# A change to a kernel

A Trainium2 kernel in raw Bass. Each change is traced through the code before it is run; then its result is given, and at the end why.

## The inputs

From the reference program:

~~~python
D_MODEL = 2048
BATCH = 1
SEQ = 256
DEPTH = 1
DEC_BATCH = 8
DEC_SEQ = 4
PAST_LEN = 2048
PAGE_SIZE = 128
CONV_WIDTH = D_MODEL // 2
CONV_K = 3
POOL_WIDTH = D_MODEL // 2
POOL_WINDOWS = (2, 4, 8, 16)
N_POOL_GROUPS = 4
POOL_GROUP = POOL_WIDTH // N_POOL_GROUPS
POOL_STATE = 15
CHUNK = 128
GMLP_WIDTH = D_MODEL // 2
GMLP_HEAD = 128
GMLP_HEADS = GMLP_WIDTH // GMLP_HEAD
N_BRANCH = 3
IN_COLS = 3 * CONV_WIDTH + POOL_WIDTH + 2 * GMLP_WIDTH + N_BRANCH * D_MODEL
N_GROUPS_MOE = 4
EXP_PER_GROUP = 4
N_EXPERTS = N_GROUPS_MOE * EXP_PER_GROUP
TOP_K = 2
D_FF_EXPERT = D_MODEL // 4
EPS = 1e-6
kernel_name = 'hybrid_conv_pool_gmlp_hmoe_step'
_drawn_inputs = setup_inputs
def setup_inputs(seed: int = 0) -> dict:
    key = jax.random.key(seed)
    ks = jax.random.split(key, 32)
    f32 = jnp.float32
    def nrm(k, shape, scale=1.0):
        return jax.random.normal(k, shape, f32) * scale
    D = D_MODEL
    return {
        'x_prompt': nrm(ks[0], (BATCH, SEQ, D)),
        'x_sample': nrm(ks[1], (DEC_BATCH, DEC_SEQ, D)),
        'c_prompt': nrm(ks[2], (BATCH, D)),
        'c_sample': nrm(ks[3], (DEC_BATCH, D)),
        'state_conv': nrm(ks[4], (DEPTH, DEC_BATCH, CONV_K - 1, CONV_WIDTH)),
        'state_pool': nrm(ks[5], (DEPTH, DEC_BATCH, POOL_STATE, POOL_WIDTH)),
        'w_ada': nrm(ks[6], (DEPTH, D, 6 * D), 0.2 * D ** -0.5),
        'b_ada': nrm(ks[7], (DEPTH, 6 * D), 0.01),
        'g_norm1': 1.0 + nrm(ks[8], (DEPTH, D), 0.05),
        'w_in': nrm(ks[9], (DEPTH, D, IN_COLS), D ** -0.5),
        'conv_w': nrm(ks[10], (DEPTH, CONV_K, CONV_WIDTH), CONV_K ** -0.5),
        'pool_w': nrm(ks[11], (DEPTH, N_POOL_GROUPS, POOL_GROUP, POOL_GROUP), POOL_GROUP ** -0.5),
        'pool_scale': 1.0 + nrm(ks[12], (DEPTH, POOL_WIDTH), 0.1),
        'g_v': 1.0 + nrm(ks[13], (DEPTH, GMLP_WIDTH), 0.05),
        'w_s': nrm(ks[14], (DEPTH, GMLP_HEADS, CHUNK, CHUNK), CHUNK ** -0.5),
        'b_s': 1.0 + nrm(ks[15], (DEPTH, GMLP_HEADS, CHUNK), 0.1),
        'w_br': nrm(ks[16], (DEPTH, N_BRANCH, CONV_WIDTH, D), CONV_WIDTH ** -0.5),
        'w_o': nrm(ks[17], (DEPTH, D, D), D ** -0.5),
        'g_norm2': 1.0 + nrm(ks[18], (DEPTH, D), 0.05),
        'w_rg': nrm(ks[19], (DEPTH, D, N_GROUPS_MOE), D ** -0.5),
        'b_rg': nrm(ks[20], (DEPTH, N_GROUPS_MOE), 0.01),
        'w_re': nrm(ks[21], (DEPTH, D, N_EXPERTS), D ** -0.5),
        'b_re': nrm(ks[22], (DEPTH, N_EXPERTS), 0.01),
        'w_gate': nrm(ks[23], (DEPTH, N_EXPERTS, D, D_FF_EXPERT), D ** -0.5),
        'w_up': nrm(ks[24], (DEPTH, N_EXPERTS, D, D_FF_EXPERT), D ** -0.5),
        'w_down': nrm(ks[25], (DEPTH, N_EXPERTS, D_FF_EXPERT, D), D_FF_EXPERT ** -0.5),
        'g_final': 1.0 + nrm(ks[26], (D,), 0.05),
    }
def setup_inputs(seed=0):
    import zlib
    import numpy as np
    out = dict(_drawn_inputs(seed))
    spreads = {}
    factors = {'b_ada': 2.971,
     'pool_scale': 4.403,
     'b_s': 4.389,
     'g_norm2': 4.323,
     'b_rg': 8.0,
     'b_re': 8.0}
    for name, (base, spread) in spreads.items():
        noise = np.random.default_rng([zlib.crc32(name.encode()), seed]).standard_normal(out[name].shape)
        drawn = base * np.exp(spread * noise) if base else spread * noise
        out[name] = __import__('jax').numpy.asarray(drawn.astype(out[name].dtype))
    for name, factor in factors.items():
        out[name] = (out[name] * factor).astype(out[name].dtype)
    return out
~~~

## The kernel

This version passes the check below. Parts that the changes do not touch are left out, as marked.

~~~python
from contextlib import ExitStack
import concourse.bass as bass
from concourse import mybir
from concourse.bass import ds
F32 = mybir.dt.float32
F32R = mybir.dt.float32r
I32 = mybir.dt.int32
ALU = mybir.AluOpType
ACT = mybir.ActivationFunctionType
AX_X = mybir.AxisListType.X
P = 128
D = 2048
KT = D // P
TP = 256
NB, NL = 8, 4
# ... lines 16 to 18 left out
NSEQ = 1 + NB
W = D // 2
WT = W // P
NPAR = 4
PST = 15
HALF = 8
NSPL = 3
NE, EPG, NG = 16, 4, 4
NR = NG + NE
FF = D // 4
FT = FF // P
CAP = 64
# ... lines 31 to 35 left out
ADA1_BLOCKS = 8
ADA_CHUNKS = 4
MIX_TILES = 48
MIX_RING = 6
# ... lines 40 to 45 left out
C_BADA, C_G1, C_G2, C_GF, C_GV, C_PS, C_CW = 0, 96, 112, 128, 144, 152, 160
N_PAR = 184
SH1, SC1, GT1, SH2, SC2, GT2 = (KT * i for i in range(6))
class Tally:
# ... lines 50 to 56 left out
    def link(self, ins):
        ins.then_inc(self.sem, 1)
        self.after()
    def after(self):
        if self.at is None:
# ... lines 62 to 66 left out
def build(nc, x_in, c_in, conv_in, pool_in, par_in, inv_in, w_ada, w_mix, w_gt, w_br, w_o, pool_w, w_s, b_s,
          w_r, b_r, w_gate, w_up, w_down, y_out, conv_out, pool_out, v_out):
    ctx = ExitStack()
    with ctx:
# ... lines 71 to 88 left out
        o_h = o_s + 2 * NSPL * HALF * P * 4 + 2 * KB
# ... lines 90 to 98 left out
        merged, = region(o_m, o_s, ("merged", [P, KT, T], F32))
# ... lines 100 to 110 left out
        wh, wl = region(o_s, o_h, ("wh", [P, NSPL, HALF, P], F32R), ("wl", [P, NSPL, HALF, P], F32R))
        hh, hl = region(o_h, o_y, ("hh", [P, KT, T], F32R), ("hl", [P, KT, T], F32R))
        mh, ml = region(o_h, o_y, ("mh", [P, KT, T], F32R), ("ml", [P, KT, T], F32R))
        proj, = region(o_y, o_p, ("proj", [P, MIX_TILES, T], F32))
        ysp, = region(o_y, o_p, ("ysp", [P, MIX_TILES, T], F32R))
        xa, sq1 = region(o_y, o_p, ("xa", [P, KT, T], F32), ("sq1", [P, KT, T], F32))
# ... lines 117 to 123 left out
        xg, hid, sg = region(o_y + 2 * KT * T * 4, o_p, ("xg", [P, KT, EPG * CAP], F32), ("hid", [P, FT, CAP], F32),
                             ("sg", [P, FT, CAP], F32))
        sT = [sT0, sT1]
        lasting = (
# ... lines 128 to 134 stand in the diff
        o_q = o_p + sum((size(shape) + 31) // 32 * 32 for _, shape, _ in lasting)
        cT, part = region(o_q, o_end, ("cT", [P, KT, 32], F32), ("part", [P, 512], F32))
        o_q2 = o_q + 4 * KB
        a1, a2, v_var, v_rs, v_t = region(
            o_q2, o_end, ("a1", [P, KT, NSEQ], F32), ("a2", [P, KT, NSEQ], F32), ("v_var", [P, T], F32),
# ... lines 140 to 143 left out
        oh, gc, tlo_b = region(o_q, o_end, ("oh", [P, 3, EPG * CAP], F32R), ("gc", [P, 3, EPG, CAP], F32),
# ... lines 145 to 150 left out
        bank = [ctx.enter_context(nc.psum_tensor(f"bank{k}", [P, 512], F32)) for k in range(8)]
# ... lines 152 to 168 left out
        gath_done, tr_done, st_done, scat_done, moe_used = (
            sem(n) for n in ("gath_done", "tr_done", "st_done", "scat_done", "moe_used"))
        sq_ready, std_ready, part_ready, hh_ready, hi_ready = (
            sem(n) for n in ("sq_ready", "std_ready", "part_ready", "hh_ready", "hi_ready"))
        hp_ready = sem("hp_ready")
        tile_saved = sem("tile_saved")
        yb_ready, vtok_a, sig_ready, mh_ready, thi_ready, exp_ready, lgp_ready = (
            sem(n) for n in ("yb_ready", "vtok_a", "sig_ready", "mh_ready", "thi_ready", "exp_ready", "lgp_ready"))
        xg_a, gu_saved, sg_ready, st_ready, ye_a = (
            sem(n) for n in ("xg_a", "gu_saved", "sg_ready", "st_ready", "ye_a"))
        dch, var_ready, mod_ready, h_ready, hl_ready, lo_ready, rs_ready = (
            sem(n) for n in ("dch", "var_ready", "mod_ready", "h_ready", "hl_ready", "lo_ready", "rs_ready"))
        vn_ready, vtok_d, yc_ready, merged_ready, ml_ready, x1_ready, tlo_ready = (
            sem(n) for n in ("vn_ready", "vtok_d", "yc_ready", "merged_ready", "ml_ready", "x1_ready", "tlo_ready"))
        exp_in, mk_ready, rounds_ready, oh_ready, gc_ready, xg_d, hid_ready, ye_d, acc_ready, round_ready, y_ready = (
            sem(n) for n in ("exp_in", "mk_ready", "rounds_ready", "oh_ready", "gc_ready", "xg_d", "hid_ready",
# ... lines 185 to 188 left out
        def mix_unit(it, k):
            if k >= 2 * MIX_RING:
                it, k = it + 1, k - 2 * MIX_RING
            s, h = k // 2, k % 2
            return (mixw[s][:, HALF * h:HALF * (h + 1), :], mix_loaded[s], it * 16 + 16, it * (2 * MIX_RING) + k, k % NSPL)
        def gate_unit(ot, k):
# ... lines 195 to 197 left out
            if k < 6:
                return (mixw[k // 2][:, HALF * (k % 2):HALF * (k % 2 + 1), :], mix_loaded[k // 2],
                        ot * 16 + 16 * (MIX_IT + 1), u, k % NSPL)
            return brw[:, HALF * (k - 6):HALF * (k - 5), :], br_loaded, ot * 16 + 16, u, k % NSPL
        def wo_unit(v, k):
            if k >= 6:
                v, k = v + 1, k - 6
            s, h = k // 2, k % 2
            return (mixw[s][:, HALF * h:HALF * (h + 1), :], mix_loaded[s], v * 16 + 16 * (MIX_IT + KT + 1),
                    v * 6 + (WO_BASE + k), k % NSPL)
        def mix_then_gates(it, k):
            return mix_unit(it, k) if it < MIX_IT - 1 or k < 2 * MIX_RING else gate_unit(0, k - 2 * MIX_RING)
        def gates_then_wo(ot, k):
            return gate_unit(ot, k) if ot < KT - 1 or k < GATE_HALVES else wo_unit(0, k - GATE_HALVES)
        from_one = {"tensor": (ada_sel, tr_done, gath_done, st_done), "scalar": (part_ready, st_ready, ye_a), "vector": (mod_ready, merged_ready, hid_ready, acc_ready, ye_d)}
        def slot_uses(k):
            return 16 * (ADA1_BLOCKS // 2) if k < 8 else 0
        block = ctx.enter_context(nc.Block())
        @block.sync
        def _(sp):
            sp.dma_start(xa[:], x_in).then_inc(x_loaded, 16)
            sp.dma_start(cT[:], c_in).then_inc(c_loaded, 16)
            sp.dma_start(par[:], par_in).then_inc(par_loaded, 16)
# ... lines 221 to 224 left out
            for k in range(8):
                sp.dma_start(ring8[k][:], ada_src(slice(KT * P * (k // 4), KT * P * (k // 4) + 512), k % 4))\
                    .then_inc(slot_loaded[k], 16)
            with sp.Fori(0, 3) as it:
                for k in range(8):
                    sp.wait_ge(ada_used, it * 8 + (k + 1))
                    sp.dma_start(ring8[k][:], ada_src(ds(it * 512 + (512 + KT * P * (k // 4)), 512), k % 4))\
# ... lines 232 to 247 left out
            with sp.Fori(1, MIX_IT) as it:
                for k in range(MIX_RING):
                    sp.wait_ge(lo_ready, it * 12 + (2 * k + 2 - 12))
                    sp.dma_start(mixw[k][:], w_mix[ds(it * MIX_RING + k, 1)].rearrange("a p k c -> p (a k) c"))\
                        .then_inc(mix_loaded[k], 16)
            def gate_load(ot, n, at_value):
                sp.wait_ge(lo_ready, at_value)
                sp.dma_start(mixw[n][:], w_gt[ds(ot * 3 + n, 1)].rearrange("a p k c -> p (a k) c"))\
                    .then_inc(mix_loaded[n], 16)
            def br_load(ot):
                sp.wait_ge(lo_ready, ot * GATE_HALVES + MIX_HALVES)
                sp.dma_start(brw[:], w_br[ds(ot, 1)].rearrange("a p k c -> p (a k) c")).then_inc(br_loaded, 16)
            def ada_load(ot, j):
                sp.wait_ge(ada_used, ot * 4 + (32 + j - 1))
                sp.dma_start(adaw[j % 2][:], ada_src(ds(ot * 512 + ADA1_BLOCKS * 512, 512), j))\
# ... lines 263 to 269 left out
            with sp.Fori(0, KT - 1) as ot:
# ... lines 271 to 279 left out
            def wo_load(v, s):
                sp.wait_ge(lo_ready, v * 6 + (WO_BASE + 2 * s + 2 - 6))
                sp.dma_start(mixw[s][:], w_o[ds(v * 3 + s, 1)].rearrange("a p k c -> p (a k) c"))\
# ... lines 283 to 286 left out
            def expert_load(n, c):
                k = (c + 3) % 12
                e = ds(n, 1)
# ... lines 290 to 299 left out
            sp.wait_ge(merged_ready, KT + 1)
            sp.dma_start(x1[:], x_in).then_inc(x1_loaded, 16)
            sp.wait_ge(ml_ready, 4)
            for c in (3, 4):
                expert_load(0, c)
            with sp.Fori(1, 5) as v:
# ... lines 306 to 312 left out
            with sp.Fori(1, NE) as n:
# ... lines 314 to 317 left out
            rounds = sp.value_load(rnd[0:1, 0:1], min_val=1, max_val=-(-T // CAP))
            with sp.If(rounds > 1):
                with sp.Fori(1, rounds) as r:
                    with sp.Fori(0, NE) as n:
                        for c in range(12):
                            sp.wait_ge(moe_used, r * (12 * NE) + n * 12 + (c + 1 - 12))
# ... lines 324 to 334 left out
        def _(gp):
# ... lines 336 to 350 left out
            gp.iota(w4[:], [[-1, 4]], base=4, channel_multiplier=0, allow_small_or_imprecise_dtypes=True)
            gp.iota(iota[:], [[1, CAP]], base=0, channel_multiplier=0,
# ... lines 353 to 362 left out
            for f in range(WT):
                cg, hc, bg, p_t = (proj[:, 4 * f + k, :] for k in range(4))
                zs = zzs[:, f]
                cw = [par[:, C_CW + 3 * f + k:C_CW + 3 * f + k + 1] for k in range(3)]
# ... lines 367 to 381 left out
                gp.tensor_tensor(yl, bg, yh.bitcast(F32), ALU.subtract).then_inc(ya_ready, 1)
# ... lines 383 to 409 left out
                chain.link(gp.tensor_tensor(p_t[:, 0:TP], mean[:, 16:NPP], pp[:, 16:NPP], ALU.subtract))
                gp.tensor_tensor(p_s, mean_s[:, :, 16:20], ps_[:, :, 16:20], ALU.subtract).then_inc(d_ready, 1)
# ... lines 412 to 417 left out
            for f in range(WT):
# ... lines 419 to 422 left out
                gp.tensor_tensor(ysp[:, 4 * f + 2, :], proj[:, 4 * f + 2, :],
                                 ysp[:, 4 * f + 3, :].bitcast(F32), ALU.subtract).then_inc(ybs_ready, 1)
            gp.wait_ge(v_stored, 16)
            gp.wait_ge(vtr_done, 6)
            for f in range(WT):
# ... lines 428 to 430 left out
                gp.tensor_tensor(ysp[:, 5 * WT + f, :], proj[:, 5 * WT + f, :],
                                 ysp[:, 4 * WT + f, :].bitcast(F32), ALU.subtract).then_inc(ycs_ready, 1)
# ... lines 433 to 439 left out
            gp.wait_ge(ada_sel, ADA1_BLOCKS + KT + 1)
# ... lines 441 to 445 left out
            gp.tensor_tensor(hs, x1[:, :, TP:T], v_rs[:, TP:T].unsqueeze(1).broadcast_to([P, KT, TS]), ALU.mult)\
                .then_inc(hs_ready, 1)
            hs4 = hs.rearrange("p f (b l) -> p f b l", l=NL)
            for k, by in enumerate((a2[:], mod[:, SH2:SH2 + KT, :])):
                gp.wait_ge(hs_ready, k + 1)
                gp.tensor_tensor(hs4, hs4, by[:, :, 1:NSEQ].unsqueeze(3).broadcast_to([P, KT, NB, NL]),
                                 (ALU.mult, ALU.add)[k]).then_inc(hs_ready, 1)
            for u in range(1, 12, 2):
# ... lines 454 to 459 left out
                for f in (0, 256):
                    f0 = 512 * q + f
                    last = gp.tensor_tensor(rest_rows(t_, f0, 256), piece[:, f:f + 256],
                                            thi[0:n, t_, f0:f0 + 256].bitcast(F32), ALU.subtract)
# ... lines 464 to 474 left out
            for f in range(3, KT, 4):
                chain.link(gp.tensor_scalar(h2[:, f, :], x1[:, f, :], par[:, C_GF + f:C_GF + f + 1], 0.0, ALU.mult, ALU.add))
# ... lines 477 to 480 left out
        def _(act):
# ... lines 482 to 485 left out
            def split_hi(unit):
                src, loaded, value, u, b = unit
                act.wait_ge(loaded, value)
                act.wait_ge(w_used, u + 1)
                act.activation(wh[:, b], src, ACT.Copy).then_inc(hi_ready, 1)
# ... lines 491 to 493 left out
            def save_part(n):
                act.wait_ge(ada_used, n * 4 + 4)
                act.wait_ge(ada_sel, n + 1)
                act.activation(part[:], bank[6][:], ACT.Copy).then_inc(part_ready, 1)
            def modulate(x, a, shift, q, n):
                act.wait_ge(h_ready, n)
                for f in (4 * q, 4 * q + 2):
                    last = act.activation(x[:, f, 0:TP], x[:, f, 0:TP], ACT.Identity, scale=a[:, f, 0:1],
                                          bias=mod[:, shift + f, 0:1])
                last.then_inc(hp_ready, 1)
            act.wait_ge(x_loaded, 16)
# ... lines 505 to 513 stand in the diff
            for k in range(NSPL):
                split_hi(mix_unit(0, k))
            def mix_step(it, s, unit):
                split_hi(unit(it, 2 * s + 3))
                act.wait_ge(w_used, it * 12 + (2 * s + 2 + NSPL))
                act.activation(proj[:, ds(it * MIX_RING + s, 1), :].rearrange("p a t -> p (a t)"),
                               bank[s][:, 0:T], ACT.Copy).then_inc(tile_saved, 1)
                split_hi(unit(it, 2 * s + 4))
            with act.Fori(0, MIX_IT - 1) as it:
                for s in range(MIX_RING):
                    mix_step(it, s, mix_unit)
            def save_vtok(u):
# ... lines 526 to 528 left out
                act.activation(vtok[0:n, tt, 512 * half_:512 * half_ + 512], bank[6 + half_][0:n, :], ACT.Copy)\
                    .then_inc(vtok_a, 1)
            for s in range(MIX_RING):
                mix_step(MIX_IT - 1, s, mix_then_gates)
                if s == 0:
                    for f in range(WT):
                        act.wait_ge(pool_mm, f + 1)
                        act.activation(proj[:, 4 * f + 2, :], bank[6 + f % 2][:, 0:T], ACT.Copy,
                                       scale=par[:, C_PS + f:C_PS + f + 1]).then_inc(yb_ready, 1)
                    act.wait_ge(d_ready, WT)
                    for k in range(2):
                        act.wait_ge(pst_stored[k], 16 * WT // 2)
                    act.wait_ge(conv_stored, 16)
                    act.activation(vsq[:], proj[:, 4 * WT:5 * WT, :], ACT.Square).then_inc(sq_ready, 1)
                if s == 1:
# ... lines 544 to 549 stand in the diff
                    act.wait_ge(w_used, ot * GATE_HALVES + (MIX_HALVES + 2 * n + 2 + NSPL))
                    act.wait_ge(merged_ready, ot + 1)
                    act.activation(sig[:, n, :], bank[n][:, 0:T], ACT.Sigmoid).then_inc(sig_ready, 1)
                    split_hi(unit(ot, 2 * n + 4))
                save_part(ot + ADA1_BLOCKS)
                for k in (9, 10, 11):
                    split_hi(unit(ot, k))
# ... lines 557 to 565 stand in the diff
            for k in range(3, 8):
                split_hi(wo_unit(4, k))
            root(3)
            for f in range(KT):
                act.wait_ge(h_ready, 4 + f + 1)
                act.activation(h2[:, f, 0:TP], h2[:, f, 0:TP], ACT.Identity, bias=mod[:, SH2 + f, 0:1])\
                    .then_inc(hp_ready, 1)
            act.wait_ge(logit_sums, 1)
            act.activation(lgp[:], bank[1][:, 0:T], ACT.Copy).then_inc(lgp_ready, 1)
            def take(u):
# ... lines 576 to 579 left out
                if u % 2 == 0:
                    last = act.activation(thi[0:n, t_, 512 * q:512 * q + 512], b[0:n, :], ACT.Copy)
                else:
                    if u >= 5:
                        act.wait_ge(tlp_ready, u - 3)
                    last = act.activation(ye[0:n, 512 * (u // 2 % 2):512 * (u // 2 % 2) + 512], b[0:n, :], ACT.Copy)
# ... lines 586 to 592 left out
            def experts(i):
                for q in range(4):
                    act.wait_ge(gath_done, i * 8 + (2 * q + 1) + 1)
                    act.activation(xg[:, 4 * q:4 * q + 2, :],
                                   bank[4].rearrange("p (a n) -> p a n", a=2) if q % 2 == 0 else
                                   bank[6].rearrange("p (a n) -> p a n", a=2), ACT.Copy).then_inc(xg_a, 1)
                for e in range(EPG):
                    m1 = i * EPG + (e + 1)
                    act.wait_ge(moe_used, m1 * 12 - 4)
                    act.wait_ge(tr_done, i * EPG + e + 1)
                    act.activation(gus[:], bank[0][:], ACT.Copy).then_inc(gu_saved, 1)
                    act.wait_ge(st_done, m1 + 1)
                    act.activation(sT[e % 2][:], bank[0][:, 0:T], ACT.Copy).then_inc(st_ready, 1)
                    act.wait_ge(tr_done, m1 + 1)
                    act.wait_ge(hid_ready, i * EPG + e + 1)
                    act.activation(sg[:], bank[1].rearrange("p (f c) -> p f c", f=FT)[:, :, 0:CAP], ACT.Silu)\
                        .then_inc(sg_ready, 1)
                    act.wait_ge(moe_used, m1 * 12)
                    act.activation(ye[:, 0:512], bank[2][:], ACT.Copy).then_inc(ye_a, 1)
            act.wait_ge(rounds_ready, 1)
            rounds = act.value_load(rnd[0:1, 0:1], min_val=1, max_val=-(-T // CAP))
            with act.Fori(0, rounds) as r:
                with act.Fori(0, NG) as g:
                    experts(r * NG + g)
            for j in range(8):
                act.wait_ge(acc_ready, rounds * (8 * NE) + (j + 2))
# ... lines 619 to 622 left out
        def _(dve):
# ... lines 624 to 627 left out
            def tt(out, a, b, op):
                return dve.tensor_tensor(out, a, b, op)
            def split_lo(unit):
                src, _, _, u, b = unit
                dve.wait_ge(hi_ready, u + 1)
                tt(wl[:, b], src, wh[:, b].bitcast(F32), ALU.subtract).then_inc(lo_ready, 1)
# ... lines 634 to 643 left out
            def seqs(ap):
                return ap[:, 1:NSEQ].unsqueeze(2).broadcast_to([P, NB, NL])
            def save_mod(n, chunk):
                dve.wait_ge(ada_sel, n + 1 + 1)
# ... lines 648 to 657 stand in the diff
                    return ap[:, :, 1:NSEQ].unsqueeze(3).broadcast_to([P, 4, NB, NL])
                xs = x[:, sl, TP:T].rearrange("p f (b l) -> p f b l", l=NL)
                chain.link(tt(xs, xs, seqs4(a[:, sl, :]), ALU.mult))
                for f in (4 * q + 1, 4 * q + 3):
                    dve.tensor_scalar(x[:, f, 0:TP], x[:, f, 0:TP], a[:, f, 0:1], mod[:, shift + f, 0:1], ALU.mult, ALU.add)
                tt(xs, xs, seqs4(mod[:, shift + 4 * q:shift + 4 * q + 4, :]), ALU.add).then_inc(h_ready, 1)
            dve.wait_ge(sums_done, 1)
# ... lines 665 to 682 stand in the diff
                for k in range(3, 15):
                    split_lo(mix_unit(it, k))
            for s in range(MIX_RING):
                for k in (2 * s + 3, 2 * s + 4):
                    split_lo(mix_then_gates(MIX_IT - 1, k))
                if s == 1:
                    dve.wait_ge(sums_done, 2)
                    rsqrt(bank[7][:, 0:T], W, 2)
                    for f in range(WT):
                        v = proj[:, 4 * WT + f, :]
                        dve.scalar_tensor_tensor(v, v, par[:, C_GV + f:C_GV + f + 1], v_rs[:], ALU.mult, ALU.mult)\
# ... lines 694 to 699 left out
            for h in range(WT):
                dve.wait_ge(mix_mm, h + 1)
                b = bank[4 + h % 4]
                u = proj[:, 5 * WT + h, :]
                tt(b[:, 0:TP].rearrange("p (n t) -> p n t", n=2), b[:, 0:TP].rearrange("p (n t) -> p n t", n=2),
                   bs[:, h, :].unsqueeze(1).broadcast_to([P, 2, P]), ALU.add)
# ... lines 706 to 711 stand in the diff
                    split_lo(unit(ot, k))
                br0 = ot * GATE_HALVES + (MIX_HALVES + 6 + NSPL)
                dst = merged[:, ds(ot, 1), :].rearrange("p a t -> p (a t)")
                dve.wait_ge(sig_ready, ot * 3 + (3 + 3))
                dve.wait_ge(w_used, br0 + 1)
                tt(gt[:, 0, :], bank[3][:, 0:T], sig[:, 0, :], ALU.mult)
                split_lo(unit(ot, 10))
                dve.wait_ge(w_used, br0 + 2)
# ... lines 720 to 725 stand in the diff
                tt(dst, dst, gt[:, 0, :], ALU.add).then_inc(merged_ready, 1)
            with dve.Fori(0, KT - 1) as ot:
                chain.loop(ot, 3)
# ... lines 729 to 738 stand in the diff
                dst = x1[:, o1, :].rearrange("p a t -> p (a t)")
                dve.wait_ge(w_used, v * 6 + (WO_BASE + 2 * s + 2 + NSPL))
                dve.scalar_tensor_tensor(dst[:, 0:TP], bank[s][:, 0:TP], gate1[:, 0:1], dst[:, 0:TP], ALU.mult, ALU.add)
                dve.wait_ge(x1_ready, v * 3 + (s + 3))
# ... lines 743 to 745 left out
            with dve.Fori(0, 4) as v:
                chain.loop(v, 3)
                for s in range(3):
                    for k in (2 * s + 3, 2 * s + 4):
                        split_lo(wo_unit(v, k))
                    save_x1(v, s)
            chain.end(4)
            for s in range(3):
                for k in (2 * s + 3, 2 * s + 4)[:1 if s == 2 else 2]:
# ... lines 755 to 761 stand in the diff
            for f in range(KT):
                dve.scalar_tensor_tensor(h2[:, f, 0:TP], x1[:, f, 0:TP], a2[:, f, 0:1], v_rs[:, 0:TP], ALU.mult,
                                         ALU.mult).then_inc(h_ready, 1)
            def rest(u):
# ... lines 766 to 768 left out
                for f in (0, 256):
                    f0 = 512 * q + f
                    last = tt(rest_rows(t_, f0, 256), bank[2 + u % 6][0:n, f:f + 256],
                              thi[0:n, t_, f0:f0 + 256].bitcast(F32), ALU.subtract)
# ... lines 773 to 782 left out
            def wide(ap, n):
                return ap.broadcast_to([P, 3, n])
            def reduce(out, src, op):
                chain.link(dve.tensor_reduce(out, src, AX_X, op))
            def top_of(src, m, eq, one, w):
                reduce(col(m), src, ALU.max)
                chain.link(tt(col(eq, 4), src, wide(col(m), 4), ALU.is_equal))
                chain.link(tt(col(eq, 4), col(eq, 4), w4[:].unsqueeze(1).broadcast_to([P, 3, 4]), ALU.mult))
                reduce(col(w), col(eq, 4), ALU.max)
                chain.link(tt(col(one, 4), col(eq, 4), wide(col(w), 4), ALU.is_equal))
            G_MAX, EQ, OHG, FIRST, SEL, M1, OH1, M2, OH2 = 0, 1, 5, 9, 10, 14, 15, 19, 20
            top_of(lg[:, :, 0:4], G_MAX, EQ, OHG, FIRST)
            chain.link(tt(col(26, 4), lg[:, :, 0:4], wide(col(G_MAX), 4), ALU.subtract))
            by_group = mk[:].rearrange("p t (g j) -> p t g j", g=NG)
            def spread(dst, four):
                dve_ = dst.rearrange("p t (g j) -> p t g j", g=NG)
                return tt(dve_, col(OHG, 4).unsqueeze(3).broadcast_to([P, 3, NG, EPG]),
                          four.unsqueeze(2).broadcast_to([P, 3, NG, EPG]), ALU.mult)
            chain.link(tt(by_group, lg[:, :, 4:20].rearrange("p t (g j) -> p t g j", g=NG),
                          col(OHG, 4).unsqueeze(3).broadcast_to([P, 3, NG, EPG]), ALU.mult))
# ... lines 803 to 806 left out
            tt(col(30), col(M2), col(M1), ALU.subtract).then_inc(exp_in, 1)
# ... lines 808 to 817 left out
            chain.link(tt(col(OH1, 4), col(OH1, 4), col(OH2, 4), ALU.add))
            chain.link(tt(col(OHG, 4), col(OHG, 4), valid[:].unsqueeze(2).broadcast_to([P, 3, 4]), ALU.mult))
            spread(mk[:], col(OH1, 4)).then_inc(mk_ready, 1)
            chain.link(spread(cb[:], col(EQ, 4)))
# ... lines 822 to 830 stand in the diff
            chain.link(dve.tensor_reduce(sc[:, 0, 0:1], sc[:, 0, 8:8 + NE], AX_X, ALU.max))
            chain.link(tt(sc[:, 0, 1:6], sc[:, 0, 0:1].broadcast_to([P, 5]), sc[:, 0, 1:6], ALU.is_gt))
            chain.link(dve.tensor_reduce(sc[:, 0, 6:7], sc[:, 0, 1:6], AX_X, ALU.add))
            dve.tensor_copy(rnd[:, 0:1], sc[:, 0, 6:7]).then_inc(rounds_ready, 1)
            rest(8)
            rest(10)
            def save_scat(j, total):
                dve.wait_ge(scat_done, total + (j + 1))
                b = 4 + 2 * (j % 2)
                for h in range(2):
                    last = tt(smp(scaled[:, j % 2, h, :]), smp(bank[b + h][:, TP:T]), seqs(mod[:, GT2 + 8 * h + j, :]), ALU.mult)
                last.then_inc(dch, 1)
                for h in range(2):
                    f = 8 * h + j
                    dve.scalar_tensor_tensor(x1[:, f, 0:TP], bank[b + h][:, 0:TP], mod[:, GT2 + f, 0:1], x1[:, f, 0:TP],
                                             ALU.mult, ALU.add)
                chain.after()
                tt(x1[:].rearrange("p (h j) t -> p h j t", h=2)[:, :, j, TP:T],
                   x1[:].rearrange("p (h j) t -> p h j t", h=2)[:, :, j, TP:T], scaled[:, j % 2], ALU.add).then_inc(acc_ready, 1)
# ... lines 850 to 859 stand in the diff
                   cb[:, :, four].unsqueeze(3).broadcast_to([P, 3, EPG, CAP]), ALU.mult).then_inc(gc_ready, 1)
                for q in range(4):
                    dve.wait_ge(gath_done, i * 8 + (2 * q + 2) + 1)
                    dve.tensor_copy(xg[:, 4 * q + 2:4 * q + 4, :],
# ... lines 864 to 874 stand in the diff
            rounds = dve.value_load(rnd[0:1, 0:1], min_val=1, max_val=-(-T // CAP))
            with dve.Fori(0, rounds) as r:
                with dve.Fori(0, NG) as g:
                    experts(r * NG + g, g)
                dve.tensor_scalar(rk[:], rk[:], -float(CAP), None, ALU.add).then_inc(round_ready, 1)
                dve.wait_ge(round_ready, r + 1)
            chain.loop(rounds, 8 * EPG * NG)
            for j in range(8):
                save_scat(j, rounds * (8 * NE))
# ... lines 884 to 886 left out
            for q in range(4):
                for f in range(4 * q, 4 * q + 3):
                    last = dve.scalar_tensor_tensor(h2[:, f, :], x1[:, f, :], par[:, C_GF + f:C_GF + f + 1], v_rs[:],
# ... lines 890 to 892 left out
        def _(pe):
# ... lines 894 to 911 left out
            def ada_select(n):
                pe.wait_ge(part_ready, n + 1 + 1)
                pe.wait_ge(mod_ready, n + 1)
                for c in range(4):
                    last = mm(bank[7][:, NSEQ * c:NSEQ * c + NSEQ], part[:, P * c:P * c + P], sel[:, 0:NSEQ], start=True, stop=True)
# ... lines 917 to 920 left out
            with pe.Fori(0, ADA1_BLOCKS // 2) as it:
                for b in range(2):
                    n = it * 2 + b
                    pe.wait_ge(part_ready, n + 1)
                    for j in range(ADA_CHUNKS):
                        ada_chunk(ring8[4 * b + j], j, slot_loaded[4 * b + j], it * 16 + 16)
                    ada_select(n)
            def half(unit, b, hi, lo, first, start, stop):
                _, _, _, u, s = unit
                pe.wait_ge(lo_ready, u + 1)
                for k in range(HALF):
                    out = bank[b][:, 0:T]
                    mm(out, wh[:, s, k, :], hi[:, first + k, :], start=start and k == 0, stop=False)
                    mm(out, wh[:, s, k, :], lo[:, first + k, :], start=False, stop=False)
                    last = mm(out, wl[:, s, k, :], hi[:, first + k, :], start=False, stop=stop and k == HALF - 1)
                last.then_inc(w_used, 1)
            def tile(unit_of, it, k, b, hi, lo):
                half(unit_of(it, k), b, hi, lo, 0, True, False)
                half(unit_of(it, k + 1), b, hi, lo, HALF, False, True)
            def mix_tile(it, s):
                pe.wait_ge(tile_saved, it * MIX_RING + (s + 1))
                pe.wait_ge(hl_ready, 2)
                half(mix_unit(it, 2 * s), s, hh, hl, 0, True, False)
                pe.wait_ge(hl_ready, 4)
                half(mix_unit(it, 2 * s + 1), s, hh, hl, HALF, False, True)
            with pe.Fori(0, MIX_IT - 1) as it:
                for s in range(MIX_RING):
                    mix_tile(it, s)
# ... lines 949 to 989 left out
            def branch(ot, n):
                pe.wait_ge([ya_ready, ybs_ready, ycs_ready][n], [WT, 2 * WT, 2 * WT][n])
                first = ysp[:, 0:4 * WT, :].rearrange("p (f k) t -> p k f t", k=4)
                hi, lo = [(first[:, 0], first[:, 1]), (first[:, 3], first[:, 2]),
                          (ysp[:, 4 * WT:5 * WT, :], ysp[:, 5 * WT:6 * WT, :])][n]
                half(gate_unit(ot, 6 + n), 3 + n, hi, lo, 0, True, True)
            def gates_step(ot):
                for n in range(3):
                    pe.wait_ge(sig_ready, ot * 3 + (n + 1))
                    tile(gate_unit, ot, 2 * n, n, hh, hl)
                    if n == 0:
                        pe.wait_ge(part_ready, ot + ADA1_BLOCKS + 1)
# ... lines 1002 to 1005 left out
                pe.wait_ge(merged_ready, ot + 1)
                for n in range(3):
                    branch(ot, n)
                    if n == 1:
                        ada_select(ot + ADA1_BLOCKS)
# ... lines 1011 to 1021 stand in the diff
            mm(bank[0][:, 0:T], ones[:], sqs[:], start=True, stop=True).then_inc(sums_done, 1)
            def logits(q):
                for c in range(4):
# ... lines 1025 to 1050 left out
            marks = mk[:].rearrange("p t e -> p (t e)")
            mm(bank[1][:, 0:3 * NE], tri[:], marks, start=True, stop=False)
            mm(bank[1][:, NE:3 * NE].rearrange("p (t e) -> p t e", e=NE), ones[:],
               mk[:, 0:1, :].broadcast_to([P, 2, NE]), start=False, stop=False)
            mm(bank[1][:, 2 * NE:3 * NE], ones[:], mk[:, 1, :], start=False, stop=True)
            mm(bank[1][:, 64:64 + 3 * NE], ones[:], marks, start=True, stop=True).then_inc(rank_done, 1)
            def scatter(j, e_before, total):
                b = 4 + 2 * (j % 2)
                pe.wait_ge(acc_ready, total + max(j - 1, 0) + 1)
                for h in range(2):
                    rows = slice(64 * h, 64 * h + 64)
                    last = mm(bank[b + h][:, 0:T], ye[rows, P * j:P * j + P], sT[e_before % 2][rows, :], start=True,
                              stop=True, tile_position=(64 * h, 0))
                last.then_inc(scat_done, 1)
            def experts(i):
                pe.wait_ge(oh_ready, i + 1)
                pe.wait_ge(acc_ready, i * (8 * EPG) + 1)
                for dp in range(8):
                    b = [4, 5, 6, 7][dp % 4]
                    if dp >= 4:
                        pe.wait_ge(xg_d if dp % 2 else xg_a, i * 4 + (dp // 2 - 1))
                    for d in range(2):
                        f0 = P * (2 * dp + d)
                        for t_, (_, n) in enumerate(TT):
                            mm(bank[b][:, 256 * d:256 * d + 256], thi[0:n, t_, f0:f0 + P], oh[0:n, t_, :],
                               start=t_ == 0, stop=False)
# ... lines 1077 to 1084 stand in the diff
                    pe.wait_ge(st_ready, m + 1)
                    if e == 0:
                        pe.wait_ge(gc_ready, i + 1)
                    for c in range(4):
# ... lines 1089 to 1094 stand in the diff
                                   tile_position=(0, 0))
                            b = mm(bank[0][CAP:2 * CAP, :], xg[:, kt, slots], up[:, k, :], start=kt == 0,
# ... lines 1097 to 1107 stand in the diff
                            last = mm(bank[0][CAP * h:CAP * h + CAP, c0:c0 + n], gc[0:n, t_, e], ident[0:n, 0:n],
                                      start=True, stop=True, tile_position=(0, CAP * h))
                    last.then_inc(st_done, 1)
# ... lines 1111 to 1116 stand in the diff
                        pe.wait_ge(slot_loaded[k], m * 16 + (16 + slot_uses(k)))
                        for b in range(2):
                            for h in range(2):
                                last = mm(bank[2 + b][CAP * h:CAP * h + CAP, :], hid[:, c, :],
                                          dring[k][:, 1024 * h + 512 * b:1024 * h + 512 * b + 512], start=c == 0,
                                          stop=c == FT - 1, tile_position=(0, CAP * h))
# ... lines 1123 to 1127 left out
            rounds = pe.value_load(rnd[0:1, 0:1], min_val=1, max_val=-(-T // CAP))
            with pe.Fori(0, rounds) as r:
                with pe.Fori(0, NG) as g:
                    experts(r * NG + g)
            pe.wait_ge(ye_a, rounds * NE + 1)
            pe.wait_ge(ye_d, rounds * NE + 1)
            for j in range(8):
                scatter(j, NE - 1, rounds * (8 * NE))
            pe.wait_ge(sqs_ready, 2)
            mm(bank[0][:, 0:T], ones[:], sqs[:], start=True, stop=True).then_inc(sums_done, 1)
def kernel(x_prompt, x_sample, c_prompt, c_sample, state_conv, state_pool, w_ada, b_ada, g_norm1, w_in,
# ... lines 1139 to 1151 left out
    c = np.pad(np.concatenate([c_prompt, c_sample]).T, ((0, 0), (0, 32 - NSEQ)))
# ... lines 1153 to 1158 left out
    inv = np.broadcast_to(inv, (P, NPAR, 16))
# ... lines 1160 to 1185 left out
~~~

## The check

Each version is built for the chip and then run in the instruction-level simulator with its race detector on. The run must end, and the outputs must be finite and agree with the reference within bounds. A version can fail by a data race, a semaphore race, a deadlock, NaN or inf, wrong values, a read of memory that it has not written, or a refusal by the build. The simulator fills memory that was never written with NaN and refuses most reads of bytes that still belong to an earlier tile.

## Change 1, to the kernel above

~~~diff
--- before.py
+++ after.py
@@ -128,7 +128,7 @@
             ("wr", [P, KT, 32], F32), ("mod", [P, 6 * KT, NSEQ], F32), ("par", [P, N_PAR], F32), ("ident", [P, P], F32),
             ("ones", [P, P], F32), ("tri", [P, P], F32), ("iota", [P, CAP], F32), ("sel", [P, NR], F32),
             ("w4", [P, 4], F32), ("br", [P, NR], F32), ("valid", [P, 3], F32), ("lg", [P, 3, NR], F32),
-            ("mk", [P, 3, NE], F32), ("cb", [P, 3, NE], F32), ("rk", [P, 3, NE], F32),
+            ("mk", [P, 3, NE], F32), ("cb", [P, 3, NE], F32), ("rk", [P, 3, NE + EPG], F32),
             ("sc", [P, 3, 40], F32), ("rnd", [P, 8], I32))
         wr, mod, par, ident, ones, tri, iota, sel, w4, br, valid, lg, mk, cb, rk, sc, rnd = region(o_p, o_end, *lasting)
         scaled, = region(o_p, o_p + size([P, KT, 32]), ("scaled", [P, 2, 2, TS], F32))
@@ -505,9 +505,9 @@
             for q in range(4):
                 act.activation(sq1[:, 4 * q:4 * q + 4, :], xa[:, 4 * q:4 * q + 4, :], ACT.Square).then_inc(sq_ready, 1)
             root(1)
-            with act.Fori(0, ADA1_BLOCKS) as n:
-                save_part(n)
             for q in range(4):
+                save_part(2 * q)
+                save_part(2 * q + 1)
                 modulate(xa, a1, SH1, q, q + 1)
                 act.wait_ge(hp_ready, q + 1)
                 act.activation(hh[:, 4 * q:4 * q + 4, :], xa[:, 4 * q:4 * q + 4, :], ACT.Copy).then_inc(hh_ready, 1)
@@ -544,6 +544,9 @@
                     root(2)
                 if s >= 3:
                     save_vtok(2 * (s - 3))
+            def merged_heads(q):
+                act.wait_ge(merged_ready, 4 * q + 4 + 1)
+                act.activation(mh[:, 4 * q:4 * q + 4, :], merged[:, 4 * q:4 * q + 4, :], ACT.Copy).then_inc(mh_ready, 1)
             def gates_step(ot, unit):
                 for n in range(3):
                     split_hi(unit(ot, 2 * n + 3))
@@ -557,9 +560,9 @@
             with act.Fori(0, KT - 1) as ot:
                 gates_step(ot, gate_unit)
             gates_step(KT - 1, gates_then_wo)
-            for q in range(4):
-                act.wait_ge(merged_ready, KT + 1)
-                act.activation(mh[:, 4 * q:4 * q + 4, :], merged[:, 4 * q:4 * q + 4, :], ACT.Copy).then_inc(mh_ready, 1)
+            for q in range(3):
+                merged_heads(q)
+            merged_heads(3)
             with act.Fori(0, 4) as v:
                 for k in range(3, 9):
                     split_hi(wo_unit(v, k))
@@ -648,10 +651,10 @@
                 bias = par[:, ds(chunk, 4)].unsqueeze(2).broadcast_to([P, 4, NSEQ])
                 tt(mod[:, ds(chunk, 4), :], bank[7][:, 0:4 * NSEQ].rearrange("p (c s) -> p c s", s=NSEQ), bias, ALU.add)\
                     .then_inc(mod_ready, 1)
-            def scales(a, first, g):
-                chain.link(dve.scalar_tensor_tensor(a[:], mod[:, first:first + KT, :], 1.0,
-                                                    par[:, g:g + KT].unsqueeze(2).broadcast_to([P, KT, NSEQ]),
-                                                    ALU.add, ALU.mult))
+            def scales(a, first, g, k0, n):
+                chain.link(dve.scalar_tensor_tensor(
+                    a[:, k0:k0 + n, :], mod[:, first + k0:first + k0 + n, :], 1.0,
+                    par[:, g + k0:g + k0 + n].unsqueeze(2).broadcast_to([P, n, NSEQ]), ALU.add, ALU.mult))
             def modulate(x, a, shift, q):
                 sl = slice(4 * q, 4 * q + 4)
                 def seqs4(ap):
@@ -665,18 +668,15 @@
             rsqrt(bank[0][:, 0:T], D, 1)
             chain.link(tt(xa[:], xa[:], v_rs[:].unsqueeze(1).broadcast_to([P, KT, T]), ALU.mult))
             dve.wait_ge(par_loaded, 48)
-            with dve.Fori(0, ADA1_BLOCKS // 2) as it:
-                save_mod(it * 2, it * 4)
-                save_mod(it * 2 + 1, it * 4 + KT)
-            dve.wait_ge(mod_ready, ADA1_BLOCKS + 1)
-            scales(a1, SC1, C_G1)
-            for q in range(5):
-                if q < 4:
-                    modulate(xa, a1, SH1, q)
-                if q >= 1:
-                    dve.wait_ge(hh_ready, q)
-                    sl = slice(4 * q - 4, 4 * q)
-                    tt(hl[:, sl, :], xa[:, sl, :], hh[:, sl, :].bitcast(F32), ALU.subtract).then_inc(hl_ready, 1)
+            for q in range(4):
+                save_mod(2 * q, SH1 + 4 * q)
+                save_mod(2 * q + 1, SC1 + 4 * q)
+                dve.wait_ge(mod_ready, 2 * q + 3)
+                scales(a1, SC1, C_G1, 4 * q, 4)
+                modulate(xa, a1, SH1, q)
+                dve.wait_ge(hh_ready, q + 1)
+                sl = slice(4 * q, 4 * q + 4)
+                tt(hl[:, sl, :], xa[:, sl, :], hh[:, sl, :].bitcast(F32), ALU.subtract).then_inc(hl_ready, 1)
             for k in range(NSPL):
                 split_lo(mix_unit(0, k))
             with dve.Fori(0, MIX_IT - 1) as it:
@@ -706,6 +706,10 @@
                 chain.link(tt(smp(b[:, TP:T]), smp(b[:, TP:T]), bs[:, h, 0:NL].unsqueeze(1).broadcast_to([P, NB, NL]),
                               ALU.add))
                 tt(u, b[:, 0:T], u, ALU.mult).then_inc(yc_ready, 1)
+            def merged_rests(q):
+                dve.wait_ge(mh_ready, q + 1)
+                sl = slice(4 * q, 4 * q + 4)
+                tt(ml[:, sl, :], merged[:, sl, :], mh[:, sl, :].bitcast(F32), ALU.subtract).then_inc(ml_ready, 1)
             def gates_step(ot, unit):
                 split_lo(unit(ot, 3))
                 for k in range(4, 10):
@@ -720,6 +724,9 @@
                 chain.link(tt(gt[:, 1, :], bank[4][:, 0:T], sig[:, 1, :], ALU.mult))
                 chain.link(tt(dst, gt[:, 0, :], gt[:, 1, :], ALU.add))
                 split_lo(unit(ot, 11))
+                if unit is gates_then_wo:
+                    for q in range(3):
+                        merged_rests(q)
                 save_mod(ot + ADA1_BLOCKS, ot * 4 + 2 * KT)
                 dve.wait_ge(w_used, br0 + 3)
                 chain.link(tt(gt[:, 0, :], bank[5][:, 0:T], sig[:, 2, :], ALU.mult))
@@ -729,10 +736,7 @@
                 gates_step(ot, gate_unit)
             chain.end(KT - 1)
             gates_step(KT - 1, gates_then_wo)
-            for q in range(4):
-                dve.wait_ge(mh_ready, q + 1)
-                sl = slice(4 * q, 4 * q + 4)
-                tt(ml[:, sl, :], merged[:, sl, :], mh[:, sl, :].bitcast(F32), ALU.subtract).then_inc(ml_ready, 1)
+            merged_rests(3)
             def save_x1(v, s):
                 o1 = ds(v * 3 + s, 1)
                 gate1 = mod[:, ds(v * 3 + (GT1 + s), 1), :].rearrange("p a s -> p (a s)")
@@ -755,7 +759,7 @@
                     split_lo(wo_unit(4, k))
                 save_x1(4, s)
             save_x1(5, 0)
-            scales(a2, SC2, C_G2)
+            scales(a2, SC2, C_G2, 0, KT)
             dve.wait_ge(sums_done, 3)
             rsqrt(bank[0][:, 0:T], D, 3)
             dve.sem_inc(rs_ready, 1)
@@ -822,9 +826,15 @@
             rest(4)
             rest(6)
             dve.wait_ge(rank_done, 1)
-            chain.link(dve.scalar_tensor_tensor(rk[:], bank[1][:, 0:3 * NE].rearrange("p (t e) -> p t e", e=NE), 1.0,
-                                                mk[:], ALU.add, ALU.mult))
-            chain.link(dve.tensor_scalar(rk[:], rk[:], -1.0, None, ALU.add))
+            chain.link(dve.scalar_tensor_tensor(rk[:, :, 0:NE], bank[1][:, 0:3 * NE].rearrange("p (t e) -> p t e", e=NE),
+                                                1.0, mk[:], ALU.add, ALU.mult))
+            chain.link(dve.tensor_scalar(rk[:, :, 0:NE], rk[:, :, 0:NE], -1.0, None, ALU.add))
+            dve.tensor_scalar(rk[:, :, NE:NE + EPG], rk[:, :, 0:EPG], -float(CAP), None, ALU.add)
+            def one_hot(four):
+                tt(oh[:].rearrange("p t (e c) -> p t e c", e=EPG),
+                   iota[:].unsqueeze(1).unsqueeze(1).broadcast_to([P, 3, EPG, CAP]),
+                   rk[:, :, four].unsqueeze(3).broadcast_to([P, 3, EPG, CAP]), ALU.is_equal).then_inc(oh_ready, 1)
+            one_hot(slice(0, EPG))
             chain.link(dve.tensor_reduce(sc[:, 0, 8:8 + NE], bank[1][:, 64:64 + 3 * NE].rearrange(
                 "p (t e) -> p e t", e=NE), AX_X, ALU.add))
             dve.tensor_scalar(sc[:, 0, 1:6], iota[:, 0:5], float(CAP), None, ALU.mult)
@@ -850,10 +860,6 @@
             def experts(i, g):
                 chain.loop(i, 8 * EPG)
                 four = ds(g * EPG, EPG)
-                dve.wait_ge(gath_done, i * 8 + 1)
-                tt(oh[:].rearrange("p t (e c) -> p t e c", e=EPG),
-                   iota[:].unsqueeze(1).unsqueeze(1).broadcast_to([P, 3, EPG, CAP]),
-                   rk[:, :, four].unsqueeze(3).broadcast_to([P, 3, EPG, CAP]), ALU.is_equal).then_inc(oh_ready, 1)
                 dve.wait_ge(oh_ready, i + 1)
                 dve.wait_ge(st_done, i * EPG + 1)
                 tt(gc[:], oh[:].bitcast(F32).rearrange("p t (e c) -> p t e c", e=EPG),
@@ -864,11 +870,16 @@
                                     bank[5 if q % 2 == 0 else 7].rearrange("p (a n) -> p a n", a=2)).then_inc(xg_d, 1)
                 for e in range(EPG):
                     m1 = i * EPG + (e + 1)
-                    for j in range(8):
+                    for j in range(6):
                         save_scat(j, i * (8 * EPG) + 8 * e)
+                    if e == EPG - 1:
+                        dve.wait_ge(gc_ready, i + 1)
+                        one_hot(ds(g * EPG + EPG, EPG))
                     dve.wait_ge(sg_ready, m1)
                     tt(hid[:], sg[:], bank[1].rearrange("p (f c) -> p f c", f=FT)[:, :, CAP:2 * CAP], ALU.mult)\
                         .then_inc(hid_ready, 1)
+                    for j in (6, 7):
+                        save_scat(j, i * (8 * EPG) + 8 * e)
                     dve.wait_ge(moe_used, m1 * 12)
                     dve.tensor_copy(ye[:, 512:1024], bank[3][:]).then_inc(ye_d, 1)
             dve.wait_ge(rounds_ready, 1)
@@ -1011,11 +1022,13 @@
             pe.wait_ge(yc_ready, WT)
             with pe.Fori(0, KT) as ot:
                 gates_step(ot)
-            pe.wait_ge(ml_ready, 4)
             with pe.Fori(0, 5) as v:
                 for s in range(3):
                     pe.wait_ge(x1_ready, v * 3 + (s + 1))
-                    tile(wo_unit, v, 2 * s, s, mh, ml)
+                    pe.wait_ge(ml_ready, 2)
+                    half(wo_unit(v, 2 * s), s, mh, ml, 0, True, False)
+                    pe.wait_ge(ml_ready, 4)
+                    half(wo_unit(v, 2 * s + 1), s, mh, ml, HALF, False, True)
             pe.wait_ge(x1_ready, 16)
             tile(wo_unit, 5, 0, 0, mh, ml)
             pe.wait_ge(sqs_ready, 1)
@@ -1077,8 +1090,6 @@
                             last = mm(bank[b][:, 256 * d:256 * d + 256], rest_rows(t_, f0, P), oh[0:n, t_, :],
                                       start=False, stop=t_ == 2)
                     last.then_inc(gath_done, 1)
-                pe.wait_ge(xg_a, i * 4 + 4)
-                pe.wait_ge(xg_d, i * 4 + 4)
                 for e in range(EPG):
                     m = i * EPG + e
                     slots = slice(CAP * e, CAP * e + CAP)
@@ -1089,6 +1100,9 @@
                         pe.wait_ge(slot_loaded[(2 * c + 3) % 12], m * 16 + (16 + slot_uses((2 * c + 3) % 12)))
                         pe.wait_ge(slot_loaded[(2 * c + 4) % 12], m * 16 + (16 + slot_uses((2 * c + 4) % 12)))
                         gate, up = ring8[(2 * c + 3) % 12], ring8[(2 * c + 4) % 12]
+                        if e == 0:
+                            pe.wait_ge(xg_a, i * 4 + (c + 1))
+                            pe.wait_ge(xg_d, i * 4 + (c + 1))
                         for k in range(4):
                             kt = 4 * c + k
                             a = mm(bank[0][0:CAP, :], xg[:, kt, slots], gate[:, k, :], start=kt == 0, stop=kt == KT - 1,
@@ -1097,11 +1111,13 @@
                                    stop=kt == KT - 1, tile_position=(0, CAP))
                         a.then_inc(moe_used, 1)
                         b.then_inc(moe_used, 1)
-                        if c == 0:
+                        if c == 1:
                             pe.wait_ge(ye_a, m + 1)
                             pe.wait_ge(ye_d, m + 1)
-                        for j in (2 * c, 2 * c + 1):
-                            scatter(j, e + 1, m * 8)
+                        if c > 0:
+                            scatter(c - 1, e + 1, m * 8)
+                    for j in (3, 4, 5):
+                        scatter(j, e + 1, m * 8)
                     pe.wait_ge(gu_saved, m + 1)
                     for t_, (c0, n) in enumerate(TT):
                         for h in range(2):
@@ -1111,6 +1127,8 @@
                     for f in range(FT):
                         last = mm(bank[1][:, P * f:P * f + P], gus[:, P * f:P * f + P], ident[:], start=True, stop=True)
                     last.then_inc(tr_done, 1)
+                    for j in (6, 7):
+                        scatter(j, e + 1, m * 8)
                     pe.wait_ge(hid_ready, m + 1 + 1)
                     for c in range(FT):
                         k = (c + 11) % 12
~~~

### Trace

**1. The diff, in order.**
- `rk` grows from [P,3,16] to [P,3,20].
- ACT interleaves `save_part(2q)`, `save_part(2q+1)` with `modulate` and the `hh` copy.
- ACT gains `merged_heads(q)`, waiting for `merged_ready` 4q+5 instead of 17.
- `scales` takes a row range.
- DVE interleaves `save_mod`, `scales`, `modulate` and the `hl` rests (bank 7, `mod`, `a1`, `xa`).
- DVE runs `merged_rests` 0 to 2 inside the last `gates_step`, and 3 after it.
- `rk` gets columns 16:20; `one_hot` is computed once before the loop, then in e=3 for the next group.
- DVE `save_scat` splits into 0..5 and 6..7 around `hid`.
- PE starts w_o at `ml_ready` 2, second halves at 4.
- PE drops the full `xg_a`/`xg_d` waits before the e loop and waits c+1 inside e=0.
- PE scatters 0..2 in c=1..3, 3..5 after them, 6..7 after `tr_done` (banks 4 to 7).

**2. First modulation.** Does the ada pipeline still close? `mod_ready` starts at one. At q=0, blocks 0 and 1 make it 3, and DVE waits `2 * q + 3` = 3; at q=2 the wait is 7 after blocks 0..5; at q=3 it is 9. The targets SH1+4q and SC1+4q equal the old it*4 and it*4+KT. ACT issues `save_part(2q)` and `save_part(2q+1)` before waiting `h_ready` q+1, so DVE gets both selections first. PE needs `part_ready` n+2 and `mod_ready` n+1 in `ada_select(n)`, and both come from work earlier in each queue. There is no cycle. `hh` is now written while later ada blocks stream into ring8 slots 0..7. The placement of ring8 is left out, so nothing is concluded about that overlap.

**3. Scales and modulate.** `scales(a1, SC1, C_G1, 4*q, 4)` writes rows 4q:4q+4 through `chain.link`. ACT reads `a[:, f, 0:1]` for f=4q and 4q+2 after `h_ready` q+1, whose increment is on a later DVE instruction. The `hl` rests wait `hh_ready` q+1, which ACT reaches after `hp_ready` q+1. The shapes [P,4,NSEQ] agree.

**4. merged to mh and ml.** `mh` shares bytes with `hh`. Can ACT overwrite `hh` while gate matmuls read it? The last `gates_step` on ACT waits `w_used` through the sixth gate half (n=2: offset 4+2+NSPL), so all readers of `hh` and `hl` are finished. In the same step DVE waits `mh_ready` 1..3; ACT needs `merged_ready` 5, 9, 13 for those, and 16 has already been reached. ACT's `split_hi` for k=11 needs branch 2 on PE, which needs `lo_ready`, `merged_ready` 16, the earlier mod saves and ACT's earlier `save_part`. No instruction there waits for `merged_rests`. The fourth pair waits 17, the final DVE add. On PE, `ml_ready` 2 covers rows 0..7, exactly the first half, and 4 covers the second half. It also follows ACT's sigmoid reads of banks 0..2. This part is sound.

**5. rk and oh.** Columns 16:20 hold rk[0:4]-64. In round r, the e=3 step of g=3 reads `ds(16, 4)`, the value group 0 has in the next round. The round's subtraction then covers all 20 columns, keeping them 64 ahead. The values are right. `oh_ready` is 1 after the first `one_hot`, and 2 in i=0, e=3; PE waits i+1. The overwrite at e=3 follows `gath_done` i*8+9 (DVE's q=3 wait, all eight gathers) and `gc_ready` i+1, so PE and DVE reads of the old `oh` are over. The growth is 64 padded bytes; the full total cannot be formed.

**6. Scatter and hid order.** Does PE scatter 6 or 7 wait for a save behind `sg_ready`? `scatter(7)` waits `acc_ready` total+6+1. With the initial one this needs six saves, 0..5, all before DVE's `sg_ready` wait. `tr_done` precedes scatter 6, so ACT can make `sg`. DVE then makes `hid` and saves 6 and 7. There is no deadlock. The `ye_a`/`ye_d` waits at c=1 still precede the first scatter.

**7. The removed xg waits.** Which banks hold gathered data at e=0? Gather dp uses `[4, 5, 6, 7][dp % 4]`:
- q=0: dp 0,1 in banks 4,5
- q=1: dp 2,3 in banks 6,7
- q=2: dp 4,5 in banks 4,5
- q=3: dp 6,7 in banks 6,7

ACT copies bank 4 or 6 and DVE bank 5 or 7, incrementing `xg_a` and `xg_d` once per q. The gathers themselves wait for at most i*4+2 (dp=6,7: dp//2-1 = 2).

Take i=0, e=0. At c=0 PE waits `xg_a` and `xg_d` 1 and reads xg rows 0..3. At c=1 it waits 2 and reads rows 4..7. Each xg read is covered. Then `if c > 0: scatter(c - 1, ...)` gives `scatter(0, 1, 0)`, with `b = 4 + 2 * (j % 2)` = 4. It writes banks 4 and 5 with `start=True`. Those banks hold the q=2 gather, whose readers increment `xg_a` and `xg_d` to 3, and PE has waited for only 2.

**8. Does another wait order that write?** The scatter waits `acc_ready` total+1, which is 1 at m=0 and the previous expert's saves at m=4, all before the q=2 copies. `ye_a` and `ye_d` m+1 also belong to the previous expert; ACT and DVE do their new xg copies afterwards. `gc_ready` i+1 is incremented by DVE before its first xg copy. `st_ready` m+1 is older too. The `slot_loaded` waits concern weight DMAs, which do not depend on xg copies of this group. PE's own `gath_done` says the gather is complete, not that it was read.

So ACT's read of bank 4 and DVE's read of bank 5 for q=2 are unordered with scatter 0. At c=2 the pattern repeats: PE waits 3, `scatter(1)` writes banks 6 and 7, and the q=3 copies need 4. The old waits `i * 4 + 4` before the e loop ordered both. The Trainium skill's "PSUM — Partial Sum Buffer" page says a TensorE write and an engine read of one bank and quadrant at once collide, so semaphores must guard banks.

**9. Is a later group different?** At i=5, m=20, e=0, c=1: `xg_a` waited 22, the q=2 copy makes 23, and `acc_ready` 161 covers only experts 0..19. The gap is the same on every trip. For e of 1 to 3, the c=3 wait of e=0 (i*4+4) already covers all copies, so the gap is limited to e=0.

**10. Weighing.** The modulation, merged, rk and hid changes hold on the printed lines. The missing order at e=0 lies in printed code and is present on every schedule, even if the c=1 matmuls usually give the copies time to finish. The forecast is a data race on PSUM banks 4 and 5 between PE's `scatter(0)` and the q=2 copies into `xg`, with banks 6 and 7 next.

Verdict before the run: it fails with a data race (chance of passing: 6 in 100).

### Result

The version failed with a data race.

~~~text
PsumBankConflict: PSUM bank conflict (core 0): PE WRITE(bank4) and the earlier Activation READ(bank4) both use PSUM bank 4, partitions 0-31, and nothing orders them: the earlier instruction is Activation instruction #460 and engine PE is only synchronized with Activation instructions through #459.
Prior Instruction I-1992 : ACT Activation wait:S[gath_done]>=R[Activation_tmp_1989] out=[dt.float32@xg_118_set+2048:[[4096, 128], [1, 512]]] in=[dt.float32@bank4_set:[[512, 128], [1, 512]], 0, 1, 0] func=ActivationFunctionType.Copy  update:S[xg_a]++1
Current Instruction I-5112 :  PE Matmult wait:S[acc_ready]>=R[PE_tmp_5109] out=[dt.float32@bank4_set:[[512, 128], [1, 288]]] in=[dt.float32@sT1_113_set:[[288, 64], [1, 288]], dt.float32@ye_111_set:[[1024, 64], [1, 128]]] start_tensor_calc=True stop_tensor_calc=True tile_size=(64, 128) tile_position=(0, 0) 
~~~

## Trying a fix

Steps 7 and 8 found it. The Activation read of bank4 writes `xg` from element 2048, row 8 of 256 columns, so it is the q=2 copy. The PE write reads `sT1`, as `scatter(0, 1, 0)` does. PE knows Activation through #459, not #460. Scatter 0 must wait for 3, scatter 1 for 4.

~~~diff
--- before.py
+++ after.py
@@ -1102,6 +1102,6 @@
                         gate, up = ring8[(2 * c + 3) % 12], ring8[(2 * c + 4) % 12]
                         if e == 0:
-                            pe.wait_ge(xg_a, i * 4 + (c + 1))
-                            pe.wait_ge(xg_d, i * 4 + (c + 1))
+                            pe.wait_ge(xg_a, i * 4 + [1, 3, 4, 4][c])
+                            pe.wait_ge(xg_d, i * 4 + [1, 3, 4, 4][c])
                         for k in range(4):
                             kt = 4 * c + k
~~~

At c=1 both waits now cover the q=2 copies before `scatter(0)` writes banks 4 and 5; at c=2 they cover q=3 before `scatter(1)` writes banks 6 and 7. The matmuls still start after two of each engine's four copies. All gathers precede these waits in PE order and neither copier needs a scatter of this group, so no cycle arises. The remaining risk is a second fault in the moved `one_hot` or `save_scat` calls, which looks small. Chance of passing: 86 in 100.

The patched version passed the check.

The run confirms that counts 3 and 4 leave no conflict; the patched version was not run on a chip. The patch cures the fault and keeps the early start. It orders a little more than the fault needs: the c=1 and c=2 matmuls need only counts 2 and 3, yet now wait for 3 and 4. Placing the larger waits after those matmuls, before `scatter(c - 1, e + 1, m * 8)`, would also serve by the printed code. Neither wait was tested alone.

## Why change 1 failed

A TensorE write into a PSUM bank needs an order after another engine's read of that bank and quadrant; the PSUM page gives this rule. The removed `i * 4 + 4` waits before the e loop supplied it.

On a chip nothing holds the scatter back either. By the PSUM page an overlap raises `PSUM_COLLISION` and corrupts reads; a scatter landing before the copy would also replace the gathered values. Whether the timing meets it is not run.

The trace in hindsight. The forecast before the first run was right, and steps 7 and 8 decided it. The message confirms the bank 4 pair on ACT; the bank 5 pair on DVE is not named, but follows from the code, as does the second pair, `scatter(1)` on banks 6 and 7 against the q=3 copies. The patched version orders all of them.

Recounting gives the same numbers in steps 4, 5, 6 and 9. Step 2 left the `ring8` placement open because those lines are left out; the patched version keeps that interleaving and passes, so the simulator finds no fault there.

To carry over. When a full wait before a loop is split into stepwise waits for its readers, check every other instruction that the full wait ordered, above all writes that reuse the PSUM banks being drained, against the count reached at that point.
